# A change to a kernel

A Trainium2 kernel in Tile. Each change is traced through the code before it is run; then its result is given, and at the end why.

## The inputs

From the reference program:

~~~python
D_MODEL = 1024
BATCH = 1
SEQ = 1024
DEPTH = 1
PLE_DIM = 256
ATT_HEADS = 8
ATT_KV_HEADS = 2
HEAD_DIM = 64
ATT_WIDTH = ATT_HEADS * HEAD_DIM
KV_WIDTH = ATT_KV_HEADS * HEAD_DIM
WINDOW = 128
BLOCK_Q = 128
ROPE_THETA = 10000.0
RWKV_HEADS = 8
RWKV_HEAD = 64
RWKV_WIDTH = RWKV_HEADS * RWKV_HEAD
DECAY_LORA = 64
AAA_LORA = 64
GATE_LORA = 128
RWKV_GN_EPS = 64e-5
ATT_COLS = ATT_WIDTH + 2 * KV_WIDTH
SHIFT_COLS = 3 * RWKV_WIDTH + DECAY_LORA + AAA_LORA + GATE_LORA
GATE_COLS = 2 * D_MODEL
IN_WIDTH = ATT_COLS + SHIFT_COLS + GATE_COLS
N_GROUPS = 4
EXPERTS_PER_GROUP = 8
N_EXPERTS = N_GROUPS * EXPERTS_PER_GROUP
TOP_K = 2
D_EXPERT = 512
MOE_BLOCK = 256
NORM_EPS = 1e-6
NEG_INF = -1e30
kernel_name = "hybrid_swa_rwkv7_hiermoe_block"
~~~

The reference program's inputs, by name, type and shape:

~~~text
x: float32 [1, 1024, 1024]
p: float32 [1, 1, 1024, 256]
positions: int32 [1, 1024]
ln_mix: float32 [1, 1024]
w_in: float32 [1, 1024, 4608]
mu_shift: float32 [1, 1792]
w0: float32 [1, 512]
w_decay_up: float32 [1, 64, 512]
a0: float32 [1, 512]
w_aaa_up: float32 [1, 64, 512]
w_gate_up: float32 [1, 128, 512]
k_k: float32 [1, 512]
k_a: float32 [1, 512]
r_k: float32 [1, 512]
ln_x_w: float32 [1, 512]
ln_x_b: float32 [1, 512]
sinks: float32 [1, 8]
w_branch_att: float32 [1, 512, 1024]
w_branch_rwkv: float32 [1, 512, 1024]
w_out: float32 [1, 1024, 1024]
ln_moe: float32 [1, 1024]
w_group: float32 [1, 1024, 4]
b_group: float32 [1, 4]
w_expert: float32 [1, 1024, 32]
b_expert: float32 [1, 32]
w_gate_e: float32 [1, 32, 1024, 512]
w_up_e: float32 [1, 32, 1024, 512]
w_down_e: float32 [1, 32, 512, 1024]
ln_ple: float32 [1, 1024]
w_ple_gate: float32 [1, 1024, 1024]
w_ple_proj: float32 [1, 256, 1024]
ln_final: float32 [1024]
~~~

## The kernel

This version passes the check below. Parts that the changes do not touch are left out, as marked.

~~~python
import math
from contextlib import ExitStack, nullcontext
from itertools import chain
import concourse.bass as bass
import concourse.tile as tile
from concourse import mybir
from concourse._compat import with_exitstack
F32 = mybir.dt.float32
F32R = mybir.dt.float32r
I32 = mybir.dt.int32
U32 = mybir.dt.uint32
AF = mybir.ActivationFunctionType
ALU = mybir.AluOpType
AX = mybir.AxisListType
PSUM = bass.MemoryType.PSUM
DRAM = bass.MemoryType.DRAM
S = 1024
D = 1024
NT = 8
NE = 32
CAP = 88
KEEP = {"1": (29, 36, 36, 999), "0": (50, 999), "x": (0, 999)}
NOV = 24
NEC = 12
ROUTE_LAG = 8
F_FR, F_PR, F_CH, F_INV = 2, 1, 1, 2
DE = 512
M_G, M_U = 4, 4
NS = 2.0 ** 26
NEP = {"ep": 4, "eb": 5}
VEC = {}
# ... lines 32 to 36 left out
NV = _o
CA = {}
# ... lines 39 to 43 left out
NCA = _o
CB = {}
# ... lines 46 to 50 left out
NCB = _o
def _splits(c, bits, n):
    out = []
    for _ in range(n):
        m, e = math.frexp(c)
        q = math.floor(m * (1 << bits))
        p = math.ldexp(q, e - bits)
        out.append(p)
        c -= p
    return out
class Kern:
    def __init__(self, tc, a):
        self.tc, self.nc, self.a = tc, tc.nc, a
    def mm(self, out, l, r, start=True, stop=True, skip=False):
        return self.nc.tensor.matmul(out, l, r, start=start, stop=stop, skip_group_check=skip)
    def tr(self, out, in_):
        k = in_.shape[0]
        return self.nc.tensor.transpose(out, in_, self.ident[:k, :k])
    def ptile(self, tag="w", bufs=None):
        return self.ps.tile([128, 512], F32, name="ps_" + tag, tag="py" if tag == "mm2" else tag, bufs=bufs or self.psb[tag])
    def blk(self, z, name, dt=F32):
        pool, n = self.big[z]
        return pool.tile([128, 4096], dt, name=name, tag="b" + z, bufs=n)
    def split_into(self, hi, lo, raw):
        self.nc.scalar.activation(hi, raw, AF.Copy)
        self.nc.vector.tensor_sub(lo, raw, hi.bitcast(F32))
    def split(self, raw, n, tag, bufs=2, eng=None):
        nc = self.nc
        shp = list(raw.shape)
        wh = self.wp.tile(shp, F32R, name=tag + "h", tag=tag + "h", bufs=bufs)
        wl = self.wp.tile(shp, F32R, name=tag + "l", tag=tag + "l", bufs=bufs)
        nc.scalar.activation(wh, raw, AF.Copy)
        (eng or nc.vector).tensor_tensor(wl, raw, wh.bitcast(F32), op=ALU.subtract)
        return wh, wl
    def stage_a_load(self, xp, ts):
        xs = []
        for t in ts:
            x = xp.tile([128, D], F32, name="x", bufs=8)
            self.nc.sync.dma_start(x, self.a["x"][t * 128:(t + 1) * 128, :])
            xs.append(x)
        return xs
# ... lines 92 to 115 left out
    def gemm_steps(self, p, wh, wl, hh, hl, hf, nk, k0=0, k1=None):
        sl = slice(hf * 512, hf * 512 + 512)
        for k in range(k0, k1 or nk):
            self.mm(p, wh[:, k, :], hh[k][:, sl], start=(k == 0), stop=False)
            self.mm(p, wh[:, k, :], hl[k][:, sl], start=False, stop=False)
            self.mm(p, wl[:, k, :], hh[k][:, sl], start=False, stop=(k == nk - 1))
            yield
    def chunk_gemm(self, wh, wl, hh, hl, hf, nk=8, tag="mm"):
        p = self.ptile(tag)
        for _ in self.gemm_steps(p, wh, wl, hh, hl, hf, nk):
            pass
        return p
    def w_cols(self, w, c0, n=128, nk=8):
        raw = self.wp.tile([128, 8, 128], F32, name="raw", tag="raw", bufs=2)
        v = raw[:, :nk, :n]
        self.nc.sync.dma_start(v, w.rearrange("(k p) n -> p k n", p=128)[:, :, c0:c0 + n])
        return v
    def w_chunks(self, w, c0, c1, nk=8):
        for c in range(c0 // 128, c1 // 128):
            wh, wl = self.split(self.w_cols(w, c * 128, nk=nk), 128, "w")
            yield c, wh, wl
    def stage_b_rwkv(self, hh, hl):
        nc = self.nc
        for c, wh, wl in self.w_chunks(self.a["w_in"], 768, 2560):
# ... lines 140 to 142 left out
            for hf in range(2):
                p = self.chunk_gemm(wh, wl, hh, hl, hf)
                t1 = self.ep.tile([128, 512], F32, name="t1", tag="ep", bufs=NEP["ep"])
# ... lines 146 to 155 left out
    def qkv_out(self, c, hf, p):
        t1 = self.ep.tile([128, 512], F32, name="t1", tag="ep", bufs=NEP["ep"])
        self.nc.scalar.activation(t1, p, AF.Copy)
        self.nc.sync.dma_start(self.qkvd[c, :, hf * 512:hf * 512 + 512], t1)
    def stage_b_qkv(self, hh, hl, c0):
        for c, wh, wl in self.w_chunks(self.a["w_in"], c0 * 128, 768):
            for hf in range(2):
                self.qkv_out(c, hf, self.chunk_gemm(wh, wl, hh, hl, hf))
    def stage_b_gates(self, hh, hl):
# ... lines 165 to 167 left out
        for c in range(20, 36):
# ... lines 169 to 173 left out
            for hf, k0, k1 in order:
# ... lines 175 to 179 left out
                t1 = self.ep.tile([128, 512], F32, name="t1", tag="ep", bufs=NEP["ep"])
# ... lines 181 to 183 left out
    def fill(self, n):
        for _ in range(n):
            next(self.filler, None)
    def rope_tables(self, pool):
        nc = self.nc
        MAGIC = 12582912.0
        n = 256
        pi = pool.tile([128, 8], I32, name="pos_i")
        nc.sync.dma_start(pi, self.a["positions"].rearrange("(t p) -> p t", p=128))
        pf = pool.tile([128, 8], F32, name="pos_f")
        nc.vector.tensor_copy(pf, pi)
        r = pool.tile([128, 8, 32], F32, name="rp_r")
        k = pool.tile([128, 8, 32], F32, name="rp_k")
        kh = pool.tile([128, 8, 32], F32, name="rp_kh")
# ... lines 198 to 217 left out
    def att_block(self, n, ap):
# ... lines 219 to 222 left out
        def rope(p, nh, dst_add):
            v = p.rearrange("p (h s f) -> p h s f", h=nh, s=2)
            ra = ap.tile([128, 8, 2, 32], F32, name="ra", bufs=1)[:, :nh]
            rb = ap.tile([128, 8, 2, 32], F32, name="rb", bufs=1)[:, :nh]
            nc.vector.tensor_tensor(ra, v, cos[:, None, None, :].to_broadcast([128, nh, 2, 32]), op=ALU.mult)
            for s in range(2):
                nc.vector.tensor_tensor(rb[:, :, s, :], v[:, :, 1 - s, :],
                                        cs[:, n, 1 + s, None, :].to_broadcast([128, nh, 32]), op=ALU.mult)
            dst_add(ra, rb)
        qkv = ap.tile([128, 6, 128], F32, name="qkv", bufs=2)
# ... lines 233 to 236 left out
        qr = ap.tile([128, 512], F32, name="qr", bufs=1)
# ... lines 238 to 242 left out
        kr = ap.tile([128, 2, 2, 64], F32, name="kr", bufs=1)
        def kadd(ra, rb):
            f = lambda t: t.rearrange("p h s f -> p h (s f)")[:, :, None, :].to_broadcast([128, 2, 2, 64])
            nc.vector.tensor_add(kr, f(ra), f(rb))
        rope(pk[:, 0:128], 2, kadd)
        V = ap.tile([128, 128], F32, name="V", bufs=3)
# ... lines 249 to 252 left out
        qT = ap.tile([128, 4, 128], F32, name="qT", bufs=2)
# ... lines 254 to 257 left out
        kT = ap.tile([128, 2, 128], F32, name="kT", bufs=3)
# ... lines 259 to 262 left out
        sm = ap.tile([128, 4, 2, 256], F32, name="sm", bufs=1)
        mx = ap.tile([128, 8], F32, name="mx", bufs=2)
# ... lines 265 to 279 left out
        nm = ap.tile([128, 8], F32, name="nm", bufs=2)
        nc.vector.tensor_max(nm, mx, self.sinks)
        se = ap.tile([128, 8], F32, name="se", bufs=2)
# ... lines 283 to 285 left out
        den = ap.tile([128, 8], F32, name="den", bufs=2)
# ... lines 287 to 291 left out
        py = self.ptile("py")
# ... lines 293 to 295 left out
        for j in range(4):
# ... lines 297 to 301 left out
            PT = ap.tile([128, 512], F32, name="PT", bufs=2)
# ... lines 303 to 313 left out
        yT = ap.tile([128, 4, 128], F32, name="yT", bufs=1)
        nc.scalar.activation(yT.rearrange("p a b -> p (a b)"), py, AF.Copy)
        nc.sync.dma_start(self.yaT.rearrange("c p t -> p c t")[:, :, tok], yT)
    def rwkv_front(self, b, rp):
        nc = self.nc
        st = {}
        tok = slice(b * 128, b * 128 + 128)
        zr = rp.tile([128, 14, 128], F32, name="zr", bufs=1)
        nc.sync.dma_start(zr, self.zT.rearrange("c p t -> p c t")[:, :, tok])
        vs = rp.tile([128, 4, 2, 64], F32, name="vs", bufs=1)
# ... lines 324 to 328 left out
        f = lambda n: rp.tile([128, 4, 128], F32, name=n, tag="f", bufs=5)
        flat = lambda t: t.rearrange("p a b -> p (a b)")
        bc = lambda n: self.vec[:, VEC[n]][:, :, None].to_broadcast([128, 4, 128])
        xw = rp.tile([128, 128], F32, name="xw", bufs=1)
# ... lines 333 to 337 left out
        sg = f("sg")
        nc.scalar.activation(flat(sg), p, AF.Tanh, scale=0.5)
        nc.scalar.activation(flat(sg), flat(sg), AF.Identity, bias=self.one)
# ... lines 341 to 348 left out
        ex = rp.tile([128, 4, 2, 65], F32, name="ex", bufs=1)
        ei = rp.tile([128, 4, 2, 64], F32, name="ei", bufs=1)
# ... lines 351 to 354 left out
        el = rp.tile([128, 4, 2, 1], F32, name="el", bufs=3)
# ... lines 356 to 361 left out
        nn = rp.tile([128, 8], F32, name="nn", bufs=2)
# ... lines 363 to 385 left out
        bk = rp.tile([128, 4, 2, 2, 64], F32, name="bk", bufs=1)
        stk = rp.tile([128, 4, 2, 2, 128], F32, name="stk", bufs=2)
# ... lines 388 to 401 left out
        bonus = rp.tile([128, 4, 128], F32, name="bonus", bufs=2)
        nc.vector.tensor_tensor(bonus, p.rearrange("p (a b) -> p a b", a=4), v, op=ALU.mult)
        st["bonus"] = bonus
        xg = rp.tile([128, 128], F32, name="xg", bufs=2)
        nc.scalar.activation(xg, zr[:, 13, :], AF.Tanh, scale=0.5)
        nc.vector.tensor_scalar(xg, xg, 0.5, 0.5, op0=ALU.mult, op1=ALU.add)
        st["xg"] = xg
        return st
    def rwkv_pairs(self, b, st, rp):
        nc = self.nc
        bk, stk = st["bk"], st["stk"]
        ab = rp.tile([128, 2, 4, 128], F32, name="ab", bufs=2)
# ... lines 414 to 430 left out
        x = rp.tile([128, 2, 4, 64], F32, name="xd", tag="f", bufs=5)
        nc.vector.tensor_tensor(x, ab[:, :, :, 0:64], self.ca[:, CA["dm"]][:, None, None, :].to_broadcast([128, 2, 4, 64]),
                                op=ALU.mult)
        xc = rp.tile([128, 8, 16], F32, name="xc", bufs=1)
        nc.vector.tensor_reduce(xc, x.rearrange("p c j (q t) -> p (c j) t q", q=4), op=ALU.add, axis=AX.X)
        nc.sync.dma_start(dA.rearrange("cj p t -> p cj t"), xc)
        sa = rp.tile([64, 16, 16], F32, name="sa", bufs=1)
        nc.sync.dma_start(sa, dA.rearrange("cj (q s) t -> (cj q) s t", q=8))
        T = rp.tile([64, 2, 16, 16], F32, name="T16", bufs=1)
        tmp = rp.tile([64, 128], F32, name="sub", bufs=1)
# ... lines 441 to 450 left out
        dc = rp.tile([128, 16, 16], F32, name="dc", bufs=1)
        nc.sync.dma_start(dc, dT.rearrange("z cj p t -> p (z cj) t"))
        st["dc"] = dc
    def rwkv_tokmajor(self, b, st, rp):
# ... lines 455 to 457 left out
        for c in range(2):
# ... lines 459 to 461 left out
            t = rp.tile([128, 4, 128], F32, name="bkt", bufs=3)
# ... lines 463 to 465 left out
        svu = [rp.tile([128, 4, 2, 64], F32, name="svu", bufs=4) for _ in range(2)]
# ... lines 467 to 474 left out
    def rwkv_inverse(self, b, st, rp):
# ... lines 476 to 481 left out
        n = lambda name: rp.tile(shp, F32, name=name, tag="td", bufs=4)
# ... lines 483 to 494 left out
        for i in range(3):
# ... lines 496 to 499 left out
            x = n("x") if i < 2 else rp.tile(shp, F32, name="tt", bufs=2)
# ... lines 501 to 503 left out
    def rwkv_chunk(self, b, c, st, nxt, rp):
# ... lines 505 to 507 left out
            st["py"] = [self.ptile("py") for _ in range(2)]
# ... lines 509 to 523 left out
        zs = rp.tile([128, 4, 64], F32, name="zs", bufs=2)
# ... lines 525 to 532 left out
        if not last:
# ... lines 534 to 539 left out
            fc = rp.tile([128, 4, 1], F32, name="fc", bufs=2)
            nc.gpsimd.tensor_tensor(fc, el[:, :, c], eln, op=ALU.mult)
            tmp = rp.tile([128, 4, 64], F32, name="tmp", bufs=2)
# ... lines 543 to 550 left out
    def rwkv_out(self, b, st, rp):
        nc = self.nc
        fy = [p[:, :256].rearrange("p (a v) -> p a v", a=4) for p in st["py"]]
        g = lambda n: rp.tile([128, 4, 128], F32, name=n, tag="g", bufs=2)
        st8 = rp.tile([128, 8], F32, name="st8", bufs=2)
# ... lines 556 to 564 left out
        vr = rp.tile([128, 8], F32, name="vr", bufs=2)
# ... lines 566 to 585 left out
        st = sts[b]
# ... lines 587 to 598 left out
    def rwkv_first(self, sts, rp):
        st = sts[0] = self.rwkv_front(0, rp)
        self.rwkv_pairs(0, st, rp)
        self.rwkv_tokmajor(0, st, rp)
        self.rwkv_inverse(0, st, rp)
    def mixer_consts(self, cp):
        nc, a = self.nc, self.a
        self.ca = cp.tile([128, NCA], F32, name="ca")
        self.ident = cp.tile([128, 128], F32, name="ident")
        nc.sync.dma_start(self.ident, a["ca"][:, CA["ident"]])
        self.omu = cp.tile([128, 14], F32, name="omu")
        self.zlast = cp.tile([128, 14], F32, name="zlast")
        self.ha0 = cp.tile([128, 4], F32, name="ha0")
        self.nka = cp.tile([128, 4], F32, name="nka")
        self.omka = cp.tile([128, 4], F32, name="omka")
        self.wdw0 = cp.tile([128, 512], F32, name="wdw0")
        self.wa = cp.tile([128, 512], F32, name="wa")
        self.wg = cp.tile([128, 512], F32, name="wg")
        self.rkb = cp.tile([128, 4, 128], F32, name="rkb")
        self.sinks = cp.tile([128, 8], F32, name="sinks")
        self.sm = cp.tile([128, 4, 64], F32, name="s_master")
        self.one = cp.tile([128, 1], F32, name="one")
        nc.vector.memset(self.one, 1.0)
        self.mhalf = cp.tile([128, 1], F32, name="mhalf")
# ... lines 623 to 638 left out
    def common(self, ctx):
        nc, tc = self.nc, self.tc
        gp = ctx.enter_context(tc.tile_pool(name="glob", bufs=1))
        self.gp = gp
        self.vec = gp.tile([128, NV], F32, name="vec")
        nc.sync.dma_start(self.vec, self.a["vec"])
        self.eps6 = gp.tile([128, 1], F32, name="eps6")
        nc.vector.memset(self.eps6, 1e-6)
        self.epsg = gp.tile([128, 1], F32, name="epsg")
        nc.vector.memset(self.epsg, 64e-5)
        dp = ctx.enter_context(tc.tile_pool(name="dram", bufs=1, space=DRAM))
        self.zT = dp.tile([14, 128, S], F32, name="zT")
        self.qkvd = dp.tile([6, 128, S], F32, name="qkvd")
        self.dA = [dp.tile([8, 128, 16], F32, name=f"dA{i}") for i in range(2)]
        self.dT = [dp.tile([2, 8, 128, 16], F32, name=f"dT{i}") for i in range(2)]
        self.gT = dp.tile([16, 128, S], F32, name="gT")
        self.yaT = dp.tile([4, 128, S], F32, name="yaT")
        self.yrT = dp.tile([4, 128, S], F32, name="yrT")
        self.mA = dp.tile([8, 128, S], F32, name="mA")
        self.x2d = dp.tile([S, D], F32, name="x2d")
        self.h2d = dp.tile([S, D], F32, name="h2d")
        self.yb = dp.tile([2 * S, D], F32, name="yb")
        self.ovt = dp.tile([NOV * CAP, 4], F32, name="ovt")
        self.ps = ctx.enter_context(tc.tile_pool(name="ps", bufs=1, space=PSUM))
        self.psb = {"mm": 2, "w": 2, "c": 2, "py": 2, "mm2": 2}
    def mixer(self):
        tc, nc = self.tc, self.nc
        R = dict(side="right")
        self.c_w = ExitStack()
        self.wp = self.c_w.enter_context(tc.tile_pool(name="wp", bufs=1, **R))
        self.ep = self.c_w.enter_context(tc.tile_pool(name="ep", bufs=1, **R))
        c_m = ExitStack()
        self.mixer_consts(c_m.enter_context(tc.tile_pool(name="mc", bufs=1, **R)))
        hb = [self.blk("0", f"h{i}", F32R) for i in range(4)]
        hh, hl = ([hb[k // 4 * 2 + i][:, (k % 4) * S:(k % 4 + 1) * S] for k in range(8)] for i in range(2))
        with tc.tile_pool(name="xp", bufs=1) as xp:
# ... lines 675 to 684 left out
        with tc.tile_pool(name="qk", bufs=1) as ap:
            self.stage_b_qkv(hh, hl, 2)
            self.cos_sin = ap.tile([128, 8, 3, 32], F32, name="cos_sin")
# ... lines 688 to 692 left out
        with tc.tile_pool(name="rp", bufs=1) as rp:
# ... lines 694 to 700 left out
    def lazy(f):
        yield from f()
    def load_y(self, z, src, name, pool):
        hi, lo = self.blk(z, name + "h", F32R), self.blk(z, name + "l", F32R)
        y = tuple([t[:, c * S:c * S + S] for c in range(4)] for t in (hi, lo))
        for h in range(2):
            for c in range(4):
                sl = slice(c * S + h * 512, c * S + h * 512 + 512)
                t = pool.tile([128, 512], F32, name="ysp", tag="ep", bufs=NEP[pool.name])
                self.nc.sync.dma_start(t, src[c, :, h * 512:h * 512 + 512])
                self.split_into(hi[:, sl], lo[:, sl], t)
            yield y
    def branch_w(self, name, c2):
        raw = self.wp.tile([128, 4, 256], F32, name="raw", tag="raw", bufs=2)
        self.nc.sync.dma_start(raw, self.a[name].rearrange("(k p) n -> p k n", p=128)[:, :, c2 * 256:c2 * 256 + 256])
        return self.split(raw, 256, "w")
    def branch(self, name, y, br, emit, tags, pool, w=None):
# ... lines 718 to 720 left out
        for c2 in range(4):
            (wh, wl), w = w, self.branch_w(name, c2 + 1) if c2 < 3 else None
            for i in range(2):
                c = 2 * c2 + i
                cs = slice(i * 128, i * 128 + 128)
                for h in range(2):
                    g = pool.tile([128, 512], F32, name="g", tag="ep", bufs=NEP[pool.name])
# ... lines 728 to 732 left out
    def branch_a(self):
        for y in self.load_y("0", self.yaT, "ya", self.ep):
            pass
        def emit(c, h, g, p):
            self.nc.vector.tensor_tensor(g, g, p, op=ALU.mult)
            self.nc.sync.dma_start(self.mA[c, :, h * 512:h * 512 + 512], g)
        yield from self.branch("w_branch_att", y, 0, emit, ("mm",), self.ep)
    def branch_b(self, eb):
        ly = self.load_y("1", self.yrT, "yb", eb)
        next(ly)
        for _ in self.filler:
# ... lines 744 to 748 left out
        def emit(c, h, g, p):
            ma = self.ep.tile([128, 512], F32, name="ma", tag="ep", bufs=NEP["ep"])
            nc.sync.dma_start(ma, self.mA[c, :, h * 512:h * 512 + 512])
            nc.vector.tensor_tensor(g, g, p, op=ALU.mult)
            nc.vector.tensor_add(g, g, ma)
            for q in range(2):
                sl = slice(c * 256, c * 256 + 256)
                self.split_into(self.mhi[2 * h + q][:, sl], self.mlo[2 * h + q][:, sl], g[:, q * 256:q * 256 + 256])
        for _ in self.branch("w_branch_rwkv", y, 1, emit, ("mm", "c"), eb):
            pass
    def load_wo(self):
        v = self.a["w_out"].rearrange("(k p) n -> p k n", p=128)
        w = []
        for n, z in enumerate("02"):
            lo, hi = self.blk(z, f"wol{n}", F32R), self.blk(z, f"woh{n}", F32R)
            for k in range(0, 8, 2):
                sl = slice(k * 512, k * 512 + 1024)
                raw = self.wp.tile([128, 2, 512], F32, name="raw", tag="raw", bufs=2)
                self.nc.sync.dma_start(raw, v[:, k:k + 2, n * 512:n * 512 + 512])
                self.split_into(hi[:, sl], lo[:, sl], raw.rearrange("p k n -> p (k n)"))
            w.append([[t[:, k * 512:k * 512 + 512] for k in range(8)] for t in (hi, lo)])
        return w
    def mean_sq(self, pool, x, tag):
        jk = pool.tile([128, D], F32, name="jk", tag="jk", bufs=1)
        m = pool.tile([128, 1], F32, name=tag + "m", tag=tag + "m", bufs=4)
        self.nc.scalar.activation(jk, x, AF.Square, accum_out=m)
        return m
    def rsqrt1(self, pool, m, tag, f=1.0):
        V = self.nc.vector
        r = pool.tile([128, 1], F32, name=tag + "r", tag=tag + "r", bufs=2)
        s = pool.tile([128, 1], F32, name=tag + "s", tag=tag + "s", bufs=2)
# ... lines 780 to 788 left out
    def rsqrt(self, pool, m, tag, bufs=2):
        nc = self.nc
        shp = list(m.shape)
        r = pool.tile(shp, F32, name=tag + "r", tag=tag + "r", bufs=bufs)
        s = pool.tile(shp, F32, name=tag + "s", tag=tag + "s", bufs=bufs)
# ... lines 794 to 796 left out
        for _ in range(3):
# ... lines 798 to 801 left out
    def w_out(self, pool, w, rt):
        nc, a = self.nc, self.a
        tags = ("mm", "c")
        self.logits = self.ptile("py")
        sq = [pool.tile([128, 2], F32, name=f"x2q{i}") for i in range(NT)]
        xs = [[None, None] for _ in range(NT)]
        side = []
        def run():
            for g in list(side):
                if next(g, None) is None:
                    side.remove(g)
        for s in range(2 * NT):
            n, i = s // NT, s % NT
            (wh, wl), tok, sl = w[n], slice(i * 128, i * 128 + 128), slice(n * 512, n * 512 + 512)
            x = xs[i][n] = pool.tile([128, 512], F32, name="x2", bufs=10)
            nc.sync.dma_start(x, a["x"][tok, sl])
            mh, ml = self.mhi[i // 2], self.mlo[i // 2]
            p = self.ptile(tags[s % 2])
            for k in range(8):
                ms = slice(k * 256 + (i % 2) * 128, k * 256 + (i % 2) * 128 + 128)
                self.mm(p, mh[:, ms], wh[k], start=(k == 0), stop=False)
                self.mm(p, mh[:, ms], wl[k], start=False, stop=False)
                self.mm(p, ml[:, ms], wh[k], start=False, stop=(k == 7))
                run()
            nc.vector.tensor_tensor(x, x, p, op=ALU.add)
            jk = pool.tile([128, 512], F32, name="jk", tag="h2", bufs=3)
            nc.scalar.activation(jk, x, AF.Square, accum_out=sq[i][:, n:n + 1])
            nc.sync.dma_start(self.x2d[tok, sl], x)
            if n == 0:
                nc.gpsimd.tensor_scalar(sq[i][:, 0:1], sq[i][:, 0:1], NS / D, NS * 1e-6, op0=ALU.mult, op1=ALU.add)
            r = self.route_norm(pool, i, xs[i], sq[i]) if n else None
            side.append(self.route_logits(pool, rt, i, x, r, n))
        while side:
            run()
    def route_consts(self, pool, keep):
        nc, a = self.nc, self.a
        self.cb = pool.tile([128, NCB], F32, name="cb")
        nc.sync.dma_start(self.cb, a["cb"])
        self.lnm = pool.tile([128, D], F32, name="lnm")
        nc.sync.dma_start(self.lnm, a["ln_moe"][None, :].to_broadcast([128, D]))
        self.wr = pool.tile([128, 8, 36], F32, name="wr")
# ... lines 843 to 846 left out
        self.br = pool.tile([128, 36], F32, name="br")
        nc.sync.dma_start(self.br[:, 0:4], a["b_group"][None, :].to_broadcast([128, 4]))
        nc.sync.dma_start(self.br[:, 4:36], a["b_expert"][None, :].to_broadcast([128, 32]))
        self.M = keep.tile([128, NT, 2, 32], F32, name="M")
        self.pk = keep.tile([128, NT, 2], F32, name="pk")
        self.C = pool.tile([128, NT + 1, 32], F32, name="C")
        nc.vector.memset(self.C[:, 0], 0.0)
        self.val = keep.tile([128, NT, 2, 4], F32, name="val")
# ... lines 855 to 859 left out
        self.jrow = keep.tile([128, NOV], F32, name="jrow")
        nc.vector.tensor_copy(self.jrow, self.cb[:, CB["jrow"]])
        self.slots = self.ptile("py")
    def route_norm(self, pool, i, xs, sq):
        nc, V = self.nc, self.nc.vector
        m = pool.tile([128, 1], F32, name="rmm", bufs=2)
        V.scalar_tensor_tensor(m, sq[:, 1:2], NS / D, sq[:, 0:1], op0=ALU.mult, op1=ALU.add)
        r = self.rsqrt1(pool, m, "rm", None)
        for n in range(2):
            sl = slice(n * 512, n * 512 + 512)
            h = pool.tile([128, 512], F32, name="h2", tag="h2", bufs=3)
            nc.scalar.activation(h, xs[n], AF.Copy, scale=r)
            nc.gpsimd.tensor_tensor(h, h, self.lnm[:, sl], op=ALU.mult)
            nc.sync.dma_start(self.h2d[i * 128:i * 128 + 128, sl], h)
        return r
    def route_logits(self, pool, rt, i, x, r, q):
# ... lines 876 to 880 left out
        hT = pool.tile([128, 4, 128], F32, name="h2T", bufs=2)
# ... lines 882 to 891 left out
    def route_tile(self, rt, i, r, pl):
        nc, V, cb = self.nc, self.nc.vector, self.cb
        cnt = [0]
        def t(*shape):
            cnt[0] += 1
            return rt.tile([128] + list(shape), F32, name=f"ro{cnt[0]}", bufs=2)
        L = t(36)
        V.scalar_tensor_tensor(L, pl, r, self.br, op0=ALU.mult, op1=ALU.add)
        def first_max(oh, src, n):
            mx, v, vm = t(1), t(n), t(1)
            V.tensor_reduce(mx, src, op=ALU.max, axis=AX.X)
            V.scalar_tensor_tensor(v, src, mx, cb[:, CB[f"desc{n}"]], op0=ALU.is_equal, op1=ALU.mult)
            V.tensor_reduce(vm, v, op=ALU.max, axis=AX.X)
            V.tensor_scalar(oh, v, vm, None, op0=ALU.is_equal)
            return mx
        G, EL = L[:, 0:4], L[:, 4:36].rearrange("p (g e) -> p g e", g=4)
# ... lines 908 to 918 left out
        M = self.M[:, i]
# ... lines 920 to 923 left out
        for _ in range(ROUTE_LAG):
# ... lines 925 to 946 left out
        for k in range(2):
            so = rt.tile([128, CAP], F32, name="so", bufs=3)
# ... lines 949 to 951 left out
    def route(self, pool, keep):
        nc, V, cb = self.nc, self.nc.vector, self.cb
        cnt = [0]
        def t(*shape):
            cnt[0] += 1
            return pool.tile([128] + list(shape), F32, name=f"rf{cnt[0]}")
        BIG = 1e6
        tt, tmp = t(96)[:CAP], t(64)[:CAP]
        self.gidx0 = keep.tile([128, 3], I32, name="gidx0")[:CAP]
        V.tensor_scalar(self.gidx0, self.slots[:CAP, 32:35], -1.0, 0.0, op0=ALU.add, op1=ALU.max)
        V.tensor_copy(tt, self.slots[:CAP, :96])
        idx = keep.tile([128, 64], I32, name="idx")[:CAP]
        V.tensor_scalar(tmp, tt[:, 0:64], 0.0, BIG, op0=ALU.is_equal, op1=ALU.mult)
        V.scalar_tensor_tensor(idx, tt[:, 0:64], -1.0, tmp, op0=ALU.add, op1=ALU.add)
        self.sidx, self.gidx = idx[:, 0:32], idx[:, 32:64]
        self.sw = keep.tile([128, 32], F32, name="sw")[:CAP]
        V.tensor_copy(self.sw, tt[:, 64:96])
        pc = self.ptile()[:, 0:32]
        self.mm(pc, cb[:, CB["ones"]], self.C[:, NT])
# ... lines 971 to 974 left out
        self.nb = keep.tile([128, 32], F32, name="nb")
        V.tensor_reduce(self.nb, cmp, op=ALU.add, axis=AX.X)
        V.tensor_reduce(n, self.nb, op=ALU.add, axis=AX.X)
        self.nover = keep.tile([128, 1], I32, name="nover")
        V.tensor_copy(self.nover, n)
    def overflow_tables(self, mo, ov):
        V = self.nc.vector
        self.ej = ov.tile([128, NOV], I32, name="ej")
        self.ovi = ov.tile([128, 2 * NT], I32, name="ovi")
        nt = [0, None]
        def t(*shape):
            n = math.prod(shape)
            if nt[1] is None or nt[0] + n > D:
                nt[:] = 0, mo.tile([128, D], F32, name="ovt", tag="y", bufs=3)
            v = nt[1][:, nt[0]:nt[0] + n]
            nt[0] += n
            return v.rearrange("p (a b) -> p a b", a=shape[0]) if len(shape) == 2 else v
        BIG = 1e6
        nb, cur = self.nb, t(32)
        V.tensor_copy(cur, nb)
        for sft in (1, 2, 4, 8, 16):
            nx = t(32)
            V.tensor_copy(nx[:, :sft], cur[:, :sft])
            V.tensor_add(nx[:, sft:], cur[:, sft:], cur[:, :32 - sft])
            cur = nx
        ost, og, under, ej = t(32), t(2 * NT), t(2 * NT), t(NOV)
        V.tensor_sub(ost, cur, nb)
        pk, mp = self.pk.rearrange("p t k -> p (t k)"), t(2 * NT, 32)
        V.tensor_tensor(mp, self.M.rearrange("p t k e -> p (t k) e"), ost[:, None, :].to_broadcast([128, 2 * NT, 32]), op=ALU.mult)
        V.tensor_reduce(og, mp, op=ALU.add, axis=AX.X)
        V.scalar_tensor_tensor(og, og, float(CAP), pk, op0=ALU.mult, op1=ALU.add)
        V.tensor_scalar(under, pk, float(CAP), BIG, op0=ALU.is_lt, op1=ALU.mult)
        V.scalar_tensor_tensor(self.ovi, og, -float(CAP), under, op0=ALU.add, op1=ALU.add)
        je = t(NOV, 32)
        V.tensor_tensor(je, self.jrow[:, :, None].to_broadcast([128, NOV, 32]),
                        cur[:, None, :].to_broadcast([128, NOV, 32]), op=ALU.is_ge)
        V.tensor_reduce(ej, je, op=ALU.add, axis=AX.X)
        V.tensor_scalar(ej, ej, 31.0, None, op0=ALU.min)
        V.tensor_copy(self.ej, ej)
    def xt(self, mo, n):
        return mo.tile([128, 1024], F32R, name=n, tag=n, bufs=2)
    def gather(self, xg, gidx):
        self.nc.gpsimd.indirect_dma_start(out=xg, out_offset=None, in_=self.h2d[:, :],
                                          in_offset=bass.IndirectOffsetOnAxis(ap=gidx, axis=0),
                                          bounds_check=S - 1, oob_is_err=False)
    def expert_rows(self, mo, xg):
        nc = self.nc
        xh = self.xt(mo, "xh")[:, :8 * CAP].rearrange("p (k t) -> p k t", k=8)
        xl = self.xt(mo, "xl")[:, :8 * CAP].rearrange("p (k t) -> p k t", k=8)
        for q in range(2):
            p = self.ptile("c")
            for k in range(4):
                c = (4 * q + k) * 128
                self.tr(p[:, k * CAP:(k + 1) * CAP], xg[:, c:c + 128])
            f = lambda t: t[:, 4 * q:4 * q + 4, :].rearrange("p a b -> p (a b)")
            p = p[:, :4 * CAP]
            nc.scalar.activation(f(xh), p, AF.Copy)
            nc.vector.tensor_sub(f(xl), p, f(xh).bitcast(F32))
        return xh, xl
    def expert_raw(self, w, z):
        n = w.shape[1]
        raw = self.blk(z, "mraw").rearrange("p (k n) -> p k n", n=n)
        v = w.rearrange("(k p) n -> p k n", p=128)
        h = v.shape[1] // 2
        for q in range(2):
            self.rawdma = self.nc.sync.dma_start(raw[:, q * h:q * h + h, :], v[:, q * h:q * h + h, :])
        return [raw]
    def pieces(self, mo, raw, n):
        nc = self.nc
        st = 1024 // n
        src = (r[:, k0:k0 + st, :] for r in raw for k0 in range(0, r.shape[1], st))
        for k0, r in enumerate(src):
            wh = mo.tile([128, st, n], F32R, name="wh", tag="mwh", bufs=3)
            wl = mo.tile([128, st, n], F32R, name="wl", tag="mwl", bufs=3)
            nc.scalar.activation(wh, r, AF.Copy)
            nc.vector.tensor_sub(wl, r, wh.bitcast(F32))
            for i in range(st):
                yield k0 * st + i, wh[:, i, :], wl[:, i, :]
    def expert_in(self, mo, x, w, mid=None, at=4):
        xh, xl = x
        p = self.ptile("mm")[:CAP]
        for k, wh, wl in self.pieces(mo, w, DE):
            if k == at and mid:
                mid()
            self.mm(p, xh[:, k, :], wh, start=(k == 0), stop=False)
            self.mm(p, xh[:, k, :], wl, start=False, stop=False)
            self.mm(p, xl[:, k, :], wh, start=False, stop=(k == 7))
        return p
    def expert_gate(self, mo, x, w, mid=None):
        p = self.expert_in(mo, x, w, mid, M_G)
        sg = mo.tile([CAP, DE], F32, name="sg", bufs=2)
        self.nc.scalar.activation(sg, p, AF.Silu)
        return sg
    def expert_up(self, mo, x, w, sg, mid=None):
        p = self.expert_in(mo, x, w, mid, M_U)
        self.nc.vector.tensor_tensor(sg, sg, p, op=ALU.mult)
    def expert_hidden(self, mo, sg):
        nc = self.nc
        p = self.ptile("w")
        for k in range(4):
            self.tr(p[:, k * CAP:(k + 1) * CAP], sg[:, k * 128:(k + 1) * 128])
        p = p[:, :4 * CAP]
        hh = mo.tile([128, 4, CAP], F32R, name="hh", bufs=2)
        hl = mo.tile([128, 4, CAP], F32R, name="hl", bufs=2)
        fl = lambda t: t.rearrange("p a b -> p (a b)")
        nc.scalar.activation(fl(hh), p, AF.Copy)
        nc.vector.tensor_sub(fl(hl), p, fl(hh).bitcast(F32))
        return hh, hl
    def expert_down(self, mo, h, w, sidx, sw):
        nc = self.nc
        hh, hl = h
        pd = [self.ptile("py")[:CAP] for _ in range(2)]
        for k, wh, wl in self.pieces(mo, w, D):
            for n in range(2):
                sl = slice(n * 512, n * 512 + 512)
                self.mm(pd[n], hh[:, k, :], wh[:, sl], start=(k == 0), stop=False)
                self.mm(pd[n], hh[:, k, :], wl[:, sl], start=False, stop=False)
                self.mm(pd[n], hl[:, k, :], wh[:, sl], start=False, stop=(k == 3))
        y = mo.tile([128, D], F32, name="y", tag="y", bufs=3)[:CAP]
        nc.scalar.activation(y[:, 0:512], pd[0], AF.Copy, scale=sw)
        nc.vector.tensor_scalar(y[:, 512:1024], pd[1], sw, None, op0=ALU.mult)
        nc.gpsimd.indirect_dma_start(out=self.yb[:, :], out_offset=bass.IndirectOffsetOnAxis(ap=sidx, axis=0),
                                     in_=y, in_offset=None, bounds_check=2 * S - 1, oob_is_err=False)
    def overflow(self, mo, ov):
        nc, tc, a = self.nc, self.tc, self.a
        val = self.val.rearrange("p t k q -> p (t k) q")
        nov = nc.values_load(self.nover[0:1, 0:1], min_val=0, max_val=NOV - 1)
        with tc.If(nov > 0):
            self.overflow_tables(mo, ov)
            xg = mo.tile([128, D], F32, name="ovxg", tag="y", bufs=3)[:CAP]
            nc.vector.memset(xg, 0.0)
            init = mo.tile([CAP, NOV, 4], F32, name="ovinit", tag="y", bufs=3)
            nc.vector.memset(init, 1e6)
            nc.sync.dma_start(self.ovt.rearrange("(j p) q -> p j q", p=CAP), init)
            for i in range(2 * NT):
                nc.gpsimd.indirect_dma_start(
                    out=self.ovt[:, :], out_offset=bass.IndirectOffsetOnAxis(ap=self.ovi[:, i:i + 1], axis=0),
                    in_=val[:, i, :], in_offset=None, bounds_check=NOV * CAP - 1, oob_is_err=False)
            with tc.For_i(0, nov) as j:
                tab = ov.tile([CAP, 4], F32, name="ovtab")
                nc.sync.dma_start(tab, self.ovt[bass.ds(j * CAP, CAP), :])
                ti = ov.tile([CAP, 4], I32, name="ovti")
                nc.vector.tensor_scalar(ti, tab, -1.0, None, op0=ALU.add)
                ev = nc.sync.value_load(self.ej[0:1, bass.ds(j, 1)], min_val=0, max_val=NE - 1)
                def raw(n):
                    w = a[n][bass.ds(ev, 1)].rearrange("a k n -> (a k) n")
                    v = w.rearrange("(k p) n -> p k n", p=128)
                    st = 1024 // v.shape[2]
                    for k in range(0, v.shape[1], st):
                        t = mo.tile([128, 1024], F32, name="ovraw", tag="y", bufs=3).rearrange("p (k n) -> p k n", k=st)
                        nc.sync.dma_start(t, v[:, k:k + st, :])
                        yield t
                self.gather(xg, ti[:, 1:2])
                x = self.expert_rows(mo, xg)
                sg = self.expert_gate(mo, x, raw("w_gate_e"))
                self.expert_up(mo, x, raw("w_up_e"), sg)
                self.expert_down(mo, self.expert_hidden(mo, sg), raw("w_down_e"), ti[:, 0:1], tab[:, 2:3])
    def moe(self, mo, keep):
        nc, tc, a = self.nc, self.tc, self.a
        wg, wu, wd = (a[n] for n in ("w_gate_e", "w_up_e", "w_down_e"))
        order = [wg[0]]
        for e in range(NE):
            order += [wu[e]] + ([wg[e + 1]] if e + 1 < NE else []) + [wd[e]]
        raws = [(self.expert_raw(w, z), z) for w, z in zip(order[:3] + order[4:9], "1110000x")]
        n, free = [9, 0], {"0": 0, "1": 0, "x": 0}
        def raw():
            r, z = raws.pop(0)
            n[1] += 1
            if not z:
                pass
            elif n[1] > KEEP[z][free[z]]:
                free[z] += 1
            elif n[0] < len(order):
                raws.append((self.expert_raw(order[n[0]], z), z))
                n[0] += 1
            return r
        ple = self.ple_in()
        last = [0]
        def step(e):
            if free["1"] > 0 and (last[0] < 1 or e >= last[0] + 3) and (free["1"] > 2 or last[0] == 0):
                if last[0] == 0:
                    last[0] = e
                next(ple, None)
        xgs = [t[:CAP] for t in self.xgs]
        def gath(e):
            if e < NE:
                self.gather(xgs[e % 3], (self.gidx0 if e < 3 else self.gidx)[:, e:e + 1])
        for e in range(2):
            gath(e)
        with tc.tile_pool(name="ov", bufs=1) as ov:
            self.overflow(mo, ov)
        late = [mo.tile([128, D], F32, name="lraw", tag="y", bufs=3) for _ in range(3)] + self.xgs[2:]
        for k, t in enumerate(late):
            nc.sync.dma_start(t, order[3][k * 128:k * 128 + 128, :])
        raws.insert(3, ([t.rearrange("p (k n) -> p k n", k=1) for t in late], None))
        nx = {}
        def rows(e):
            nx["x"] = self.expert_rows(mo, xgs[e % 3])
            gath(e + 3)
        def hidden(e, sg):
            nx["h"] = self.expert_hidden(mo, sg)
        rows(0)
        x = nx["x"]
        sg = self.expert_gate(mo, x, raw())
        for e in range(NE):
            more = e + 1 < NE
            self.expert_up(mo, x, raw(), sg, (lambda: rows(e + 1)) if more else None)
            step(e)
            if more:
                x = nx["x"]
                nsg = self.expert_gate(mo, x, raw(), lambda: hidden(e, sg))
            else:
                hidden(e, sg)
            self.expert_down(mo, nx["h"], raw(), self.sidx[:, e:e + 1], self.sw[:, e:e + 1])
            sg = nsg
            if e == 0:
                gath(2)
            if e % 3 == 0:
                step(e)
        for _ in ple:
# ... lines 1195 to 1197 left out
        raw = self.blk("1", "ppr")
# ... lines 1199 to 1226 left out
    def ple_proj(self, i, n):
        th, tl, wh, wl = self.ple
        p = self.ptile("c")
        for k in range(2):
            t = slice(k * S + i * 128, k * S + i * 128 + 128)
            w = slice(k * D + n * 512, k * D + n * 512 + 512)
            self.mm(p, th[:, t], wh[:, w], start=(k == 0), stop=False)
            self.mm(p, th[:, t], wl[:, w], start=False, stop=False)
            self.mm(p, tl[:, t], wh[:, w], start=False, stop=(k == 1))
        self.nc.scalar.activation(self.pps[i][:, n * 512:n * 512 + 512], p, AF.Copy, scale=0.5)
    def tail_x(self, pool, mo, i):
        nc = self.nc
        tok = slice(i * 128, i * 128 + 128)
        m = pool.tile([128, 2], F32, name="rpm2", bufs=3)
        x = self.xgs[i % 6 - 3] if i % 6 >= 3 else mo.tile([128, D], F32, name="x3", tag="mwh", bufs=3)
        with self.tc.issue_after(self.yin.ins) if i else nullcontext():
            nc.sync.dma_start(x, self.x2d[tok, :])
        for q in range(2):
            sl = slice(q * 512, q * 512 + 512)
            y = mo.tile([128, 2, 512], F32, name="yin", tag="mwl", bufs=3)
            self.yin = nc.sync.dma_start(y, self.yb.rearrange("(t k) d -> t k d", k=2)[tok, :, sl])
            for k in range(2):
                nc.vector.tensor_add(x[:, sl], x[:, sl], y[:, k])
            nc.scalar.activation(y[:, 0], x[:, sl], AF.Square, accum_out=m[:, q:q + 1])
        return x, m
    def tail_front(self, pool, mo, x, m):
# ... lines 1253 to 1262 left out
        ms = pool.tile([128, 1], F32, name="rpm", bufs=2)
        nc.vector.tensor_add(ms, m[:, 0:1], m[:, 1:2])
        return x, th, tl, self.rsqrt1(pool, ms, "rp", 4.0)
    def tail_back(self, pool, mo, i, lnf, xt, pp, out):
# ... lines 1267 to 1270 left out
        m = pool.tile([128, 3], F32, name="rfm2", bufs=2)
# ... lines 1272 to 1274 left out
        for n, (c0, w, tag) in enumerate(parts):
            sl = slice(c0, c0 + w)
            p = self.ptile(tag)[:, :w]
            for j, (k, wh, wl) in enumerate(self.pg):
                ks = slice(k * 128, k * 128 + 128)
                self.mm(p, th[:, ks], wh[:, sl], start=(j == 0), stop=False)
                self.mm(p, th[:, ks], wl[:, sl], start=False, stop=False)
                self.mm(p, tl[:, ks], wh[:, sl], start=False, stop=(j == 7))
            sg = mo.tile([128, 512], F32, name="psg", tag="sg", bufs=2)[:, :w]
            nc.scalar.activation(sg, p, AF.Tanh, scale=r)
            nc.vector.scalar_tensor_tensor(sg, sg, 1.0, pp[:, sl], op0=ALU.add, op1=ALU.mult)
            nc.vector.tensor_add(x[:, sl], x[:, sl], sg)
            nc.scalar.activation(sg, x[:, sl], AF.Square, accum_out=m[:, n:n + 1])
            if last:
                (nc.gpsimd if n == 2 else nc.vector).tensor_tensor(x[:, sl], x[:, sl], lnf[:, sl], op=ALU.mult)
            if n == 1:
                ms = pool.tile([128, 1], F32, name="rfm", bufs=2)
# ... lines 1292 to 1294 left out
        if last:
            nc.vector.scalar_tensor_tensor(ms, m[:, 2:3], NS / D, ms, op0=ALU.mult, op1=ALU.add)
        r = self.rsqrt1(pool, ms, "rf", None if last else 1.0)
        if last:
            nc.scalar.activation(x[:, :512], x[:, :512], AF.Copy, scale=r)
            nc.vector.tensor_scalar(x[:, 512:], x[:, 512:], r, None, op0=ALU.mult)
            for sl in (slice(0, 512), slice(512, D)):
                nc.sync.dma_start(out[tok, sl], x[:, sl])
        else:
            nc.vector.scalar_tensor_tensor(x, x, r, lnf, op0=ALU.mult, op1=ALU.mult)
            nc.sync.dma_start(out[tok, :], x)
    def load_pg(self, mo):
        nc = self.nc
        v = self.a["w_ple_gate"].rearrange("(k p) n -> p k n", p=128)
        self.pg = []
        st = self.blk("x", "pgr")
        raws = [st[:, n * D:n * D + D] for n in range(4)] + self.xgs + [mo.tile([128, D], F32, name="pgr7", tag="y", bufs=3)]
        prev = self.rawdma
        for k0, k1 in ((0, 6), (6, 8)):
            with self.tc.issue_after(prev.ins):
                for k in range(k0, k1):
                    nc.sync.dma_start(raws[k], v[:, k, :])
            for k in range(k0, k1):
                if k % 4 == 0:
                    hi, lo = (self.blk("10"[k // 4], f"pg{c}{k}", F32R) for c in "hl")
                sl = slice(k % 4 * D, k % 4 * D + D)
                g = self.vec[:, VEC["ln_ple"]][:, k:k + 1]
                nc.scalar.activation(hi[:, sl], raws[k], AF.Copy, scale=g)
                nc.vector.scalar_tensor_tensor(lo[:, sl], raws[k], g, hi[:, sl].bitcast(F32),
                                               op0=ALU.mult, op1=ALU.subtract)
                self.pg.append((k, hi[:, sl], lo[:, sl]))
            prev = yield
    def tail(self, pool, mo, out):
# ... lines 1328 to 1330 left out
        lnf = mo.tile([128, D], F32, name="lnf", tag="y", bufs=3)
        xs = {0: self.tail_x(pool, mo, 0)}
        pg.send(self.yin)
        nc.sync.dma_start(lnf, a["ln_final"][None, :].to_broadcast([128, D]))
        fr = {0: self.tail_front(pool, mo, *xs.pop(0))}
        xs[1] = self.tail_x(pool, mo, 1)
        for i in range(NT):
            if i + 2 < NT:
                xs[i + 2] = self.tail_x(pool, mo, i + 2)
            if i + 1 < NT:
                fr[i + 1] = self.tail_front(pool, mo, *xs.pop(i + 1))
            self.tail_back(pool, mo, i, lnf, fr.pop(i), self.pps[i], out)
    def run(self, out):
        tc = self.tc
        with ExitStack() as ctx:
            self.common(ctx)
            self.big = {"0": (ctx.enter_context(tc.tile_pool(name="big0", bufs=1, side="right")), 4)}
            self.mixer()
            self.post_mixer(out)
    def post_mixer(self, out):
        tc, nc = self.tc, self.nc
        with ExitStack() as ctx:
            keep = ctx.enter_context(tc.tile_pool(name="keep", bufs=1))
            self.big["1"] = (ctx.enter_context(tc.tile_pool(name="big1", bufs=1)), 3)
            with tc.tile_pool(name="big2", bufs=1) as b2:
                self.big["2"] = (b2, 3)
                with tc.tile_pool(name="eb", bufs=1) as eb:
# ... lines 1358 to 1361 left out
                rt = c_rt.enter_context(tc.tile_pool(name="rt", bufs=1, side="right"))
                self.route_consts(rt, keep)
                self.ident = keep.tile([128, 128], F32, name="identk")
                nc.vector.tensor_copy(self.ident, self.cb[:, CB["ident"]])
                with tc.tile_pool(name="op", bufs=1, side="right") as op:
                    self.w_out(op, w, rt)
            self.big["x"] = ctx.enter_context(tc.tile_pool(name="bigx", bufs=1)), 1
            xp = ctx.enter_context(tc.tile_pool(name="xgp", bufs=1))
            self.xgs = [xp.tile([128, D], F32, name=f"xg{i}") for i in range(3)]
            with tc.tile_pool(name="ro", bufs=1, side="right") as ro:
                self.route(ro, keep)
            c_rt.close()
            mo = ctx.enter_context(tc.tile_pool(name="mo", bufs=1, side="right"))
            self.moe(mo, keep)
            with tc.tile_pool(name="tail", bufs=1) as tp:
                self.tail(tp, mo, out)
def host_consts():
# ... lines 1379 to 1392 left out
    same = (p[:, None] // 64) == (p[None] // 64)
# ... lines 1394 to 1407 left out
    cb[:, CB["ecap"]] = float(CAP) * (1 + np.arange(NEC))[None]
    cb[:, CB["jrow"]] = np.arange(NOV)[None]
    return ca, cb
def host_arrays(inputs):
# ... lines 1412 to 1429 left out
INS = ["x", "p", "positions", "vec", "ca", "cb", "w_in", "w0", "w_decay_up", "w_aaa_up", "w_gate_up", "sinks",
       "w_branch_att", "w_branch_rwkv", "w_out", "ln_moe", "w_group", "b_group", "w_expert", "b_expert",
       "w_gate_e", "w_up_e", "w_down_e", "w_ple_gate", "w_ple_proj", "ln_final"]
def hybrid_layer_kernel(tc, a, out):
    Kern(tc, a).run(out)
def kernel(**inputs):
# ... lines 1436 to 1441 left out
    aps = {n: nc.dram_tensor(f"in_{n}_dram", h[n].shape, mybir.dt.from_np(h[n].dtype), kind="ExternalInput").ap()
           for n in INS}
    out = nc.dram_tensor("out_0_dram", (1, S, D), F32, kind="ExternalOutput").ap()
# ... lines 1445 to 1449 left out
~~~

## The check

Each version is built for the chip and then run in the instruction-level simulator with its race detector on. The run must end, and the outputs must be finite and agree with the reference within bounds. A version can fail by a data race, a semaphore race, a deadlock, NaN or inf, wrong values, a read of memory that it has not written, or a refusal by the build. The simulator fills memory that was never written with NaN and refuses most reads of bytes that still belong to an earlier tile. Tile gives a tile its slot at its first write; tiles of one tag take their slots in the order in which the code first writes them, while other ready work may be reordered; a deadlock over slots is found when the kernel is built. The race detector takes semaphore waits and drains, with what follows from them, as order. Queue order serves between TensorE's matmuls and transposes, except in the row-tile case below; on another engine it does not order a compute instruction's write after an earlier compute instruction's read, whatever the distance. It also counts as data races, when nothing orders them, two engines on one PSUM bank and 32-partition quadrant, reads included; two matmuls from different row tiles of one tiling mode into one bank and quadrant; and two Pool instructions in which different Q7 cores both read or both write the same 16 partitions, the cores being counted from each operand's start partition. A wait on an engine's compute instruction covers its earlier compute instructions. Most reads of SBUF or PSUM bytes last written under another tensor's name are refused, padding included.

## Change 1, to the kernel above

~~~diff
--- before.py
+++ after.py
@@ -985,7 +985,7 @@
         def t(*shape):
             n = math.prod(shape)
             if nt[1] is None or nt[0] + n > D:
-                nt[:] = 0, mo.tile([128, D], F32, name="ovt", tag="y", bufs=3)
+                nt[:] = 0, mo.tile([128, D], F32, name="ovt", tag="mwl", bufs=3)
             v = nt[1][:, nt[0]:nt[0] + n]
             nt[0] += n
             return v.rearrange("p (a b) -> p a b", a=shape[0]) if len(shape) == 2 else v
@@ -1090,7 +1090,7 @@
                 self.mm(pd[n], hh[:, k, :], wh[:, sl], start=(k == 0), stop=False)
                 self.mm(pd[n], hh[:, k, :], wl[:, sl], start=False, stop=False)
                 self.mm(pd[n], hl[:, k, :], wh[:, sl], start=False, stop=(k == 3))
-        y = mo.tile([128, D], F32, name="y", tag="y", bufs=3)[:CAP]
+        y = self.yp.tile([128, D], F32, name="y", tag="y", bufs=3)[:CAP]
         nc.scalar.activation(y[:, 0:512], pd[0], AF.Copy, scale=sw)
         nc.vector.tensor_scalar(y[:, 512:1024], pd[1], sw, None, op0=ALU.mult)
         nc.gpsimd.indirect_dma_start(out=self.yb[:, :], out_offset=bass.IndirectOffsetOnAxis(ap=sidx, axis=0),
@@ -1101,9 +1101,9 @@
         nov = nc.values_load(self.nover[0:1, 0:1], min_val=0, max_val=NOV - 1)
         with tc.If(nov > 0):
             self.overflow_tables(mo, ov)
-            xg = mo.tile([128, D], F32, name="ovxg", tag="y", bufs=3)[:CAP]
+            xg = mo.tile([128, D], F32, name="ovxg", tag="xl", bufs=2)[:CAP]
             nc.vector.memset(xg, 0.0)
-            init = mo.tile([CAP, NOV, 4], F32, name="ovinit", tag="y", bufs=3)
+            init = mo.tile([CAP, NOV, 4], F32, name="ovinit", tag="mwh", bufs=3)
             nc.vector.memset(init, 1e6)
             nc.sync.dma_start(self.ovt.rearrange("(j p) q -> p j q", p=CAP), init)
             for i in range(2 * NT):
@@ -1121,7 +1121,7 @@
                     v = w.rearrange("(k p) n -> p k n", p=128)
                     st = 1024 // v.shape[2]
                     for k in range(0, v.shape[1], st):
-                        t = mo.tile([128, 1024], F32, name="ovraw", tag="y", bufs=3).rearrange("p (k n) -> p k n", k=st)
+                        t = mo.tile([128, 1024], F32, name="ovraw", tag="mwl", bufs=3).rearrange("p (k n) -> p k n", k=st)
                         nc.sync.dma_start(t, v[:, k:k + st, :])
                         yield t
                 self.gather(xg, ti[:, 1:2])
@@ -1159,13 +1159,16 @@
         def gath(e):
             if e < NE:
                 self.gather(xgs[e % 3], (self.gidx0 if e < 3 else self.gidx)[:, e:e + 1])
+        late = [self.yp.tile([128, D], F32, name="lraw", tag="y", bufs=3) for _ in range(3)] + self.xgs[2:]
+        def late_load(k):
+            nc.sync.dma_start(late[k], order[3][k * 128:k * 128 + 128, :])
+        for k in range(3):
+            late_load(k)
         for e in range(2):
             gath(e)
         with tc.tile_pool(name="ov", bufs=1) as ov:
             self.overflow(mo, ov)
-        late = [mo.tile([128, D], F32, name="lraw", tag="y", bufs=3) for _ in range(3)] + self.xgs[2:]
-        for k, t in enumerate(late):
-            nc.sync.dma_start(t, order[3][k * 128:k * 128 + 128, :])
+        late_load(3)
         raws.insert(3, ([t.rearrange("p (k n) -> p k n", k=1) for t in late], None))
         nx = {}
         def rows(e):
@@ -1308,7 +1311,7 @@
         v = self.a["w_ple_gate"].rearrange("(k p) n -> p k n", p=128)
         self.pg = []
         st = self.blk("x", "pgr")
-        raws = [st[:, n * D:n * D + D] for n in range(4)] + self.xgs + [mo.tile([128, D], F32, name="pgr7", tag="y", bufs=3)]
+        raws = [st[:, n * D:n * D + D] for n in range(4)] + self.xgs + [self.yp.tile([128, D], F32, name="pgr7", tag="y", bufs=3)]
         prev = self.rawdma
         for k0, k1 in ((0, 6), (6, 8)):
             with self.tc.issue_after(prev.ins):
@@ -1328,7 +1331,7 @@
         nc, a = self.nc, self.a
         pg = self.load_pg(mo)
         next(pg)
-        lnf = mo.tile([128, D], F32, name="lnf", tag="y", bufs=3)
+        lnf = self.yp.tile([128, D], F32, name="lnf", tag="y", bufs=3)
         xs = {0: self.tail_x(pool, mo, 0)}
         pg.send(self.yin)
         nc.sync.dma_start(lnf, a["ln_final"][None, :].to_broadcast([128, D]))
@@ -1366,6 +1369,7 @@
                 with tc.tile_pool(name="op", bufs=1, side="right") as op:
                     self.w_out(op, w, rt)
             self.big["x"] = ctx.enter_context(tc.tile_pool(name="bigx", bufs=1)), 1
+            self.yp = ctx.enter_context(tc.tile_pool(name="yp", bufs=1))
             xp = ctx.enter_context(tc.tile_pool(name="xgp", bufs=1))
             self.xgs = [xp.tile([128, D], F32, name=f"xg{i}") for i in range(3)]
             with tc.tile_pool(name="ro", bufs=1, side="right") as ro:
~~~

### Trace

1. The diff, hunk by hunk.
   - `overflow_tables`: scratch "ovt" goes from mo tag "y" to mo tag "mwl" (3 slots of 4 KiB).
   - `expert_down`: its `y` goes from mo tag "y" to `self.yp` tag "y", 3 slots of [128, 1024] F32.
   - `overflow`: `ovxg` goes to tag "xl" (2 slots), `ovinit` to "mwh" (3 slots).
   - `raw` inside the overflow loop: "ovraw" goes to "mwl".
   - `moe`: the three `lraw` tiles come from `self.yp` tag "y", and their DMAs move ahead of the first gathers and of `self.overflow`. `late_load(3)`, into `self.xgs[2]`, stays behind it.
   - `load_pg` and `tail`: "pgr7" and "lnf" go to `self.yp`.
   - `post_mixer`: pool "yp" is opened between "bigx" and "xgp".

2. "ovt" in "mwl". The widths taken are 32 for `cur`, 5 × 32 for the `nx` tiles, 32 + 32 + 32 + 24 for `ost, og, under, ej`, then 512 for `mp`: 192 + 120 + 512 = 824. `je` needs 24 × 32 = 768, and 824 + 768 exceeds 1024, so a second tile is taken. Two of three "mwl" slots are in use. Both are last read inside `overflow_tables` (`V.tensor_reduce(ej, je, ...)` and `V.tensor_copy(self.ej, ej)`), ahead of the first "ovraw". They free in time.

3. "ovinit" in "mwh". It is [88, 24, 4] F32, 384 bytes per partition, under the 4 KiB slot. The memset writes it and one DMA reads it. Its slot returns once that DMA completes, and the first `wh` of the loop has two other slots besides.

4. "ovxg" in "xl". `xg` is memset before the loop and gathered into in each trip, so it keeps one of two slots for the whole loop. `expert_rows` takes `self.xt(mo, "xl")` once per trip and needs the other. Each trip's `xl` is last read by the matmuls of `expert_up`; the body is traced once, so its `xl` is one tile and every trip uses the same slot. After the loop, `rows(0)` uses the tag with `xg` finished. F32 and F32R are both 4 bytes, so 1024 elements fit either way. No cycle here.

5. "ovraw" in "mwl", beside `wl`. Does a piece need more than three slots? `src` is a generator over a generator, so raw t0 is written, then wl0, then raw t1, then wl1. Before wl1, slots hold t0, wl0 and t1. t0 is last read by the activation to `wh` and the subtraction to wl0, neither of which waits for wl1, so its slot passes on. For `w_gate_e`, `st` = 1024 / 512 = 2 gives four raws; for `w_down_e`, `st` = 1 gives four. The pattern is the same through the last trip.

6. The `lraw` tiles. `late` makes three tiles of `self.yp` tag "y", bufs=3, and
   `for k in range(3): late_load(k)`
   writes all three by DMA. First writes decide the slots, so these DMAs take slots 0, 1 and 2 of that tag. When do they free? The tiles go into the list through `raws.insert(3, ...)`, which runs after `self.overflow(mo, ov)`. The list order is wg[0], wu[0], wg[1], then this entry, which is `order[3]` = wd[0]. The pops are: `expert_gate(mo, x, raw())` takes wg[0]; `expert_up` of e = 0 takes wu[0]; the gate of e = 1 takes wg[1]; `expert_down` of e = 0 takes the `late` entry. So their only readers are the activations and subtractions in `pieces` of that `expert_down`, all behind the overflow block in the program.

7. Who asks for a "y" slot of yp between those writes and those reads? The loop body in `overflow` ends with
   `self.expert_down(mo, self.expert_hidden(mo, sg), ...)`
   and `expert_down` now does `y = self.yp.tile([128, D], F32, name="y", tag="y", bufs=3)[:CAP]`. The first write of that `y`, `nc.scalar.activation(y[:, 0:512], pd[0], ...)`, is the fourth first write of the tag. All three slots hold `lraw` data not yet read. The `y` in the loop therefore waits on a release of an `lraw` tile.

8. Can the release come first through reordering? The readers in expert 0's `expert_down` write `wh` and `wl` tiles of tags "mwh" and "mwl". Tiles of one tag are first written in code order, and the overflow block writes "mwh" (`ovinit`, then every `wh` in its loop) and "mwl" (`ovt`, `ovraw`, `wl`) earlier. So expert 0's `wh` and `wl` stand behind the overflow's. The block is also `with tc.If(nov > 0)` with `For_i` inside, scheduled as a unit: nothing from outside can be placed between its instructions. Expert 0's reads cannot go inside it, and they cannot go ahead of it because of the tag order. The cycle is: overflow `y` needs an `lraw` slot; the `lraw` release needs expert 0's `pieces`; those need "mwh" and "mwl" first writes that follow the overflow block, which cannot end without `y`.

9. Does it depend on the data? `nov` may be 0 at run time, in which case the branch is skipped. The slot for `y` is given while the kernel is scheduled, though, and the body is traced once whatever `nov` is. The wait is thus met in the build on any input. Before the change the three `lraw` tiles came after the overflow call, so the loop's `y` had only tiles ahead of it that finish within the block.

10. Remaining places. `late_load(3)` writes `self.xgs[2]` after the overflow; the first gather into it is `gath(2)`, issued after `expert_down` of e = 0 has read it, so that order stands. "pgr7" and "lnf" follow the last `y` tiles in the same tag; "pgr7" is read by `load_pg`, and `lnf` is held to the end, which leaves no further claimant in the printed lines. `self.yp` is set in `post_mixer` before `moe`. It takes 12 KiB while "ro" and "rt" are open, and the printed "y" uses in mo, also 12 KiB, go away; the total cannot be formed because tile sizes are left out in `route`, `route_tile`, `ple_in` and others. Lines of `moe`, `ple_in`, `tail` and `post_mixer` that are left out are not relied upon.

11. Weighing. Steps 2 to 5 close and step 10 shows no race. Steps 6 to 9 give a cycle over the three yp "y" slots that holds on every schedule and is met when the slots are assigned, before any simulation. The forecast is a deadlock found by the build, with the overflow's `y` waiting for the `lraw` tiles. A shortage of space is the only rival, and nothing printed points to one.

Verdict before the run: it deadlocks (chance of passing: 4 in 100).

### Result

The version deadlocked.

~~~text
DeadlockException: Deadlock detected!
Tile y_9844 (needed by I-9561, BassTileConditionalBlock from kernel.py::1102) is waiting for a slot of tag 'y' (without tag= or offset=, a tile's tag is its name) of pool 'yp' (bufs=3); all of that tag's slots are held by lraw_9532, lraw_9533, lraw_9534.
Tile mraw_9871 (needed by I-9872, InstDMACopy from kernel.py::1040) is waiting for a slot of tag 'b1' of pool 'big1' (bufs=3); all of that tag's slots are held by mraw_9508, mraw_9511, mraw_9514.
Tile mraw_10087 (needed by I-10088, InstDMACopy from kernel.py::1040) is waiting for a slot of tag 'b0' of pool 'big0' (bufs=4); all of that tag's slots are held by mraw_9517, mraw_9520, mraw_9523, mraw_9526.
If the tiles on a line above must be live at the same time, raise bufs= for their tag or give some of them another tag.
  line 1449, in kernel: with tile.TileContext(nc) as tc:
~~~

## Trying a fix

Steps 6 to 8 found it: y_9844, needed inside the conditional block I-9561, waits for tag 'y' of pool 'yp', whose three slots lraw_9532, lraw_9533 and lraw_9534 hold. The overflow's y needs a slot elsewhere; mo's "mwh" keeps the early loads and adds no space.

~~~diff
--- before.py
+++ after.py
@@ -1081,5 +1081,5 @@
         nc.vector.tensor_sub(fl(hl), p, fl(hh).bitcast(F32))
         return hh, hl
-    def expert_down(self, mo, h, w, sidx, sw):
+    def expert_down(self, mo, h, w, sidx, sw, dest=None):
         nc = self.nc
         hh, hl = h
@@ -1091,5 +1091,6 @@
                 self.mm(pd[n], hh[:, k, :], wl[:, sl], start=False, stop=False)
                 self.mm(pd[n], hl[:, k, :], wh[:, sl], start=False, stop=(k == 3))
-        y = self.yp.tile([128, D], F32, name="y", tag="y", bufs=3)[:CAP]
+        ypool, ytag = dest or (self.yp, "y")
+        y = ypool.tile([128, D], F32, name="y", tag=ytag, bufs=3)[:CAP]
         nc.scalar.activation(y[:, 0:512], pd[0], AF.Copy, scale=sw)
         nc.vector.tensor_scalar(y[:, 512:1024], pd[1], sw, None, op0=ALU.mult)
@@ -1129,5 +1130,5 @@
                 sg = self.expert_gate(mo, x, raw("w_gate_e"))
                 self.expert_up(mo, x, raw("w_up_e"), sg)
-                self.expert_down(mo, self.expert_hidden(mo, sg), raw("w_down_e"), ti[:, 0:1], tab[:, 2:3])
+                self.expert_down(mo, self.expert_hidden(mo, sg), raw("w_down_e"), ti[:, 0:1], tab[:, 2:3], (mo, "mwh"))
     def moe(self, mo, keep):
         nc, tc, a = self.nc, self.tc, self.a
~~~

In the overflow, y follows the last wh in "mwh"; a slot frees through matmuls that never wait for y, and the scatter releases y within the trip. Expert 0's y still uses yp, but its pieces have read the lraw tiles by then. Each slot stays 4 KiB, so space is unchanged. The two mraw waits look like followers of the stuck block; a second cycle or a left-out user of a tag is the remaining risk, judged small. Chance of passing: 88 in 100.

The patched version passed the check.

The run confirms that the cycle over the yp slots is gone and that the build fits with pool "yp" in place; the patched version was not run on a chip. The patch cures the fault. All three early `late_load` calls stay. The printed code shows no other place to mend.

## Why change 1 failed

Tiles of one tag that stay live across a conditional block count against every first write of that tag inside it, because the block is scheduled as a unit, as the description of Tile's `If` says. A slot that only work behind the block can free is never free within it. Before the change the `lraw` tiles were made and loaded after `self.overflow(mo, ov)`, so the overflow's `y` followed only tiles that finish within the block.

On a chip. The build stops while the instructions are being ordered, so no program exists and nothing reaches a chip.

The trace in hindsight. Steps 6 to 8 decided it, and the message bears them out.

Step 2 is false in its count: "32 + 32 + 32 + 24 for `ost, og, under, ej`". `og` and `under` are `t(2 * NT)`, 16 wide each, so the four take 32 + 16 + 16 + 24 = 88. The total is 192 + 88 + 512 = 792, not 824. Adding `je`'s 768 still exceeds 1024, so two tiles stand.

Step 10 left the space sum open. The patched version builds with the same yp pool and the same slot sizes, so space was not the obstacle. The trace did not foresee the two `mraw` waits. They are gone in the patched version, which leaves those loads unchanged, so they followed from the first wait.

To carry over. When loads into a tag are moved ahead of a conditional block, check whether any code called inside the block first-writes a tile of that tag, and whether the loaded tiles' last reads cannot be scheduled before the block: if the loaded tiles still to be read, together with the tiles of that tag that must be live at once inside the block, exceed `bufs`, the build deadlocks.
